# A change to a kernel

A Trainium2 kernel in raw Bass. Each change is traced through the code before it is run; then its result is given, and at the end why.

## The inputs

From the reference program:

~~~python
D_MODEL = 1024
BATCH = 1
SEQ = 256
DEPTH = 1
CHUNK = 64
CONV_CH = D_MODEL
CONV_K = 31
D_INNER = 2 * D_MODEL
HEAD_DIM = 64
N_HEADS = D_INNER // HEAD_DIM
N_GROUPS = 8
HEADS_PER_GROUP = N_HEADS // N_GROUPS
D_STATE = 128
SSM_CONV_K = 4
XBC_CH = D_INNER + 2 * N_GROUPS * D_STATE
FFN_HIDDEN = ((8 * D_MODEL // 3 + 255) // 256) * 256
RMS_EPS = 1e-6
LN_EPS = 1e-5
OFF_Z = 2 * CONV_CH
OFF_XBC = OFF_Z + D_INNER
OFF_DT = OFF_XBC + XBC_CH
OFF_GATE = OFF_DT + N_HEADS
IN_COLS = OFF_GATE + 2 * D_MODEL
LRU_HEADS = 16
LRU_HEAD_DIM = 64
D_LRU = LRU_HEADS * LRU_HEAD_DIM
SC_GROUPS = 8
SC_GROUP_DIM = 64
D_SC = SC_GROUPS * SC_GROUP_DIM
D_MIX = D_LRU + D_SC
D_IN = 2 * D_LRU + 3 * D_SC
LRU_CONV_WIDTH = 4
SC_CONV_WIDTH = 3
RG_C = 8.0
D_FF = 3 * D_MODEL
FFN_CONV_WIDTH = 3
EPS = 1e-6
_drawn_inputs = setup_inputs
def setup_inputs(seed=0):
    out = dict(first_inputs(seed))
    for name, value in second_inputs(seed + 1).items():
        if name != "x":
            out[name + "_2"] = value
    return out
def setup_inputs(seed=0):
    import zlib
    import numpy as np
    out = dict(_drawn_inputs(seed))
    spreads = {}
    factors = {'gate_b': 8.0,
     'glu_b': 4.783,
     'conv_ln_b': 5.726,
     'conv_pw_b': 3.452,
     'ssm_conv_b': 2.689,
     'norm1_g_2': 5.926,
     'lru_conv_b_2': 27.568,
     'lru_ba_2': 64.0,
     'lru_bx_2': 64.0,
     'norm2_g_2': 46.376,
     'final_g_2': 7.493}
    for name, (base, spread) in spreads.items():
        noise = np.random.default_rng([zlib.crc32(name.encode()), seed]).standard_normal(out[name].shape)
        drawn = base * np.exp(spread * noise) if base else spread * noise
        out[name] = jnp.asarray(drawn.astype(out[name].dtype))
    for name, factor in factors.items():
        out[name] = (out[name] * factor).astype(out[name].dtype)
    return out
~~~

## The kernel

This version passes the check below. Parts that the changes do not touch are left out, as marked.

~~~python
from contextlib import ExitStack
import numpy as np
import concourse.bass as bass
from concourse import mybir
F32 = mybir.dt.float32
F32R = mybir.dt.float32r
ALU = mybir.AluOpType
ACT = mybir.ActivationFunctionType
P = 128
T = 256
D = 1024
KD = D // P
TT = T // P
PIECE = 8 * P
RING = 8
# ... lines 16 to 23 left out
HPG = HEADS // GROUPS
HD = 64
D_INNER = 2 * D
SSM_K = 4
FFN = 2816
KF = FFN // P
# ... lines 30 to 32 left out
LRU_K = 4
# ... lines 34 to 36 left out
FFN_K = 3
# ... lines 38 to 52 left out
UP1 = MIX0 + KD
DOWN1 = UP1 + 2 * KF
LRUX0 = DOWN1 + KF
# ... lines 56 to 62 left out
NATIVE = frozenset(GLU_NATIVE) | frozenset([LOOP0 + 8 * i + n for i in range(GROUPS - 1) for n in OUT_AT]) | frozenset(range(TAIL0, PW0))
LOW_AT = (1, 4, 7)
LOW = [LOOP0 + 8 * i + n for i in range(GROUPS - 1) for n in LOW_AT if LOOP0 + 8 * i + n < GATES0 + LEAD]
# ... lines 66 to 71 stand in the diff
          ("ffn_pre_g", KD), ("ffn_post_g", KD), ("norm1_g_2", KD), ("lru_conv_w_2", KD * LRU_K),
          ("lru_conv_b_2", KD), ("lru_ba_2", KD), ("lru_bx_2", KD), ("lru_lambda_2", KD),
          ("sc_conv_w_2", KSC * SC_K), ("norm2_g_2", KD), ("ffn_conv_w_2", 2 * KF2 * FFN_K),
# ... lines 75 to 103 left out
def split_order(p, turn=0):
    return sum(q not in NATIVE and q not in LOW for q in range(p)) + 1 + (6 - len(LOW_AT) if p < GATES0 else 8) * turn
# ... lines 106 to 110 left out
        self.sem, self.n, self.turn = sem, 0, None
    def value(self):
        return self.n if self.turn is None else self.n + self.per * self.turn
    def up(self, instruction):
        instruction.then_inc(self.sem, 1)
        self.n += 1
        return self.value()
# ... lines 118 to 122 left out
def hybrid_kernel(nc, x_in, weights, params_in, w_dt, lru_w, consts, out):
    cs_dram = nc.dram_tensor("cs_dram", [HEADS + HPG, T], F32).ap()
    stack = ExitStack()
    with stack:
        def sb(name, shape, dt=F32, scope=stack):
            return scope.enter_context(nc.sbuf_tensor(name, shape, dt))
        def sem(name):
            return stack.enter_context(nc.semaphore(name))
        raw = sb("raw", [P, RING, PIECE])
        w_hi = sb("w_hi", [P, RING, PIECE], F32R)
        w_lo = sb("w_lo", [P, RING, PIECE], F32R)
        x = sb("x", [P, KD, T])
        h = sb("h", [P, KD, 2 * T], F32R)
        h_lo, h_hi = h[:, :, 0:T], h[:, :, T:2 * T]
        par = sb("par", [P, NPAR])
# ... lines 138 to 147 stand in the diff
        ident = cst[:, 0:P]
        ones = cst[:, P:2 * P]
        mask = cst[:, 2 * P:5 * P]
        s1 = ExitStack()
        v = sb("v", [P, KD, PAD + T], scope=s1)
        acc = sb("acc", [P, KD, T], scope=s1)
        s1.close()
        s2 = ExitStack()
# ... lines 156 to 160 left out
        m_wide = sb("m_wide", [P, KD, T])
# ... lines 162 to 180 left out
        ysum = sb("ysum", [P, TT], scope=s3)
        s3.close()
        s4 = ExitStack()
# ... lines 184 to 189 stand in the diff
        a_t = sb("a_t", [P, KD, T], scope=s5)
        th = sb("th", [P, KD, T], scope=s5)
        bd = sb("bd", [P, KD, 2, P], scope=s5)
        sc = sb("sc", [P, KSC, T], scope=s5)
        lru = sb("lru", [P, KD, T], scope=s5)
        sc_sum = sb("sc_sum", [P, T], scope=s5)
        u2 = sb("u2", [P, 2, LRU_K - 1 + T], scope=s5)
        bias_x = sb("bias_x", [P, KD], scope=s5)
        s5.close()
# ... lines 199 to 206 left out
        rs, rs2 = mean[:, :], sq_sum[:, 1, :]
        A = [stack.enter_context(nc.psum_tensor(f"A{i}", [P, 512], F32)) for i in range(4)]
        B = stack.enter_context(nc.psum_tensor("B", [P, 4, 512], F32))
        sums = A[3][:, 0:TT]
        rstd = A[3][:, T:2 * T]
# ... lines 212 to 225 left out
        UP1_BANKS = [A[n][:, 0:T] for n in range(4)] + [B[:, n, 0:T] for n in (1, 2, 0, 3)]
        UP2_BANKS = [B[:, n, 0:T] for n in range(3)] + [A[0][:, 0:T], B[:, 3, 0:T]] + [A[n][:, 0:T] for n in (1, 2, 3)]
        weighted_hi, weighted_lo = hid_hi[:, 2 * KD:3 * KD, :], hid_lo[:, 2 * KD:3 * KD, :]
        early_up = m_wide[:, 0:4, :]
        UP1_WIDE = [A[n][:, :] for n in range(4)] + [B[:, n, :] for n in (1, 2, 0, 3)]
        up1_sums, up1_rstd = B[:, 3, 0:TT], B[:, 3, T:2 * T]
        DVE_OUT = 6
        pool_rstd = B[:, 2, T:2 * T]
        DOWN_BANKS = [B[:, n, :] for n in (1, 2, 0, 3)] + [A[n][:, :] for n in range(4)]
        down_sums, down_rstd = B[:, 1, 0:TT], B[:, 1, T:2 * T]
# ... lines 236 to 241 stand in the diff
            return A[2][:, (c % 2) * T:(c % 2 + 1) * T]
        def sc_bank(n):
# ... lines 244 to 250 left out
        hi_ready, lo_ready, pieces_done = sem("hi_ready"), sem("lo_ready"), sem("pieces_done")
# ... lines 252 to 257 left out
        act_steps, dve_steps, pool_steps = sem("act_steps"), sem("dve_steps"), sem("pool_steps")
        dt_raw_ready, dt_raw_used, cs_ready, tok_psum, scale_read = (
            sem("dt_raw_ready"), sem("dt_raw_used"), sem("cs_ready"), sem("tok_psum"), sem("scale_read"))
        gates_ready, rs_ready, rs2_ready, scaled = sem("gates_ready"), sem("rs_ready"), sem("rs2_ready"), sem("scaled")
# ... lines 262 to 270 left out
        m_copied = sem("m_copied")
# ... lines 272 to 275 left out
        copied, xp_ready, bd_ready, bd_drained, a_ready, m2_ready, mult_ready, gelu_ready = (
            sem("copied"), sem("xp_ready"), sem("bd_ready"), sem("bd_drained"), sem("a_ready"), sem("m2_ready"),
# ... lines 278 to 282 left out
        out_ready, stored = sem("out_ready"), sem("stored")
        half_copied, up_half = sem("half_copied"), sem("up_half")
        output_done = sem("output_done")
# ... lines 286 to 291 stand in the diff
            return par[:, bass.ds(c + AT[name], 1)]
        block = stack.enter_context(nc.Block())
        @block.sync
        def _(sp_):
# ... lines 296 to 298 left out
            def load_first_piece(half_w, landed):
                at = slice(half_w * PIECE // 2, (half_w + 1) * PIECE // 2)
                sp_.dma_start(raw[:, 0, at], weights[0, :, 0, at]).then_inc(landed, 16)
# ... lines 302 to 308 left out
            for p, src in enumerate(stream_order()):
# ... lines 310 to 313 left out
                if p >= RING:
                    if p - RING in NATIVE:
                        sp_.wait_ge(pieces_done, p - RING + 1)
                    elif p - RING in LOW:
                        sp_.wait_ge(low_added[(p - RING - LOOP0) % RING], 16 * low_turn(p - RING))
                    else:
                        sp_.wait_ge(lo_ready, split_order(p - RING))
# ... lines 321 to 325 left out
            for c in range(0, DVE_OUT, 2):
                sp_.wait_ge(out_ready, c // 2 + 1)
                sp_.dma_start(out[:, c:c + 2, :], m_wide[:, c:c + 2, :]).then_inc(stored, 16)
            sp_.wait_ge(stored, 16 * (DVE_OUT // 2 + KD - DVE_OUT))
        @block.gpsimd
        def _(pool):
# ... lines 332 to 337 left out
            def rsqrt(n):
                pool.wait_ge(mean_ready, n)
                nc.gpsimd.tensor_tensor(scale[:, :], moment[:, :], half[:, :], ALU.pow).then_inc(scale_ready, 1)
            rsqrt(1)
            pool.wait_ge(const_loaded, 16)
            nc.gpsimd.tensor_tensor(stack_of[:, :], ident[:, 0:HEADS], ident[:, HEADS:2 * HEADS], ALU.add).then_inc(pool_steps, 1)
            for q in range(2, 4):
                pool.wait_ge(pool_steps, q - 1)
                nc.gpsimd.tensor_tensor(stack_of[:, :], stack_of[:, :], ident[:, q * HEADS:(q + 1) * HEADS],
                                        ALU.add).then_inc(pool_steps if q == 2 else stack_ready, 1)
# ... lines 348 to 366 left out
        def _(pe):
            mm = nc.tensor.matmul
            def tile(slot, j, hi, lo, dst, first, last, free=False):
                wh = w_hi[:, slot, j * P:(j + 1) * P]
                wl = w_lo[:, slot, j * P:(j + 1) * P]
                mm(dst, wh, lo, start=first, stop=False, skip_group_check=free)
                mm(dst, wh, hi, start=False, stop=False, skip_group_check=free)
                return mm(dst, wl, hi, start=False, stop=last, skip_group_check=free)
            def native_loaded(p, turn=0):
                pe.wait_ge(loaded[p % RING], 16 * (p // RING + 1) + 16 * turn)
            def native_piece(p, dst, operand, ready=None):
# ... lines 378 to 382 left out
                ins.then_inc(pieces_done, 1)
            def chunk_piece(p, turn, dst, hi, lo, operand=None):
                if p in LOW:
                    pe.wait_ge(low_added[(p - LOOP0) % RING], 16 * low_turn(p) + 16 * turn)
                else:
                    pe.wait_ge(lo_ready, split_order(p, turn))
# ... lines 389 to 392 left out
                ins.then_inc(pieces_done, 1)
            def wide_piece(p, turn, bank):
                pe.wait_ge(lo_ready, split_order(p, turn))
                for k in range(KD):
                    mm(bank, w_hi[:, p % RING, k * P:(k + 1) * P], h[:, k, :], start=k == 0, stop=False,
                       skip_group_check=True)
                    ins = mm(bank[:, 0:T], w_lo[:, p % RING, k * P:(k + 1) * P], h_hi[:, k, :], start=False,
                             stop=k == KD - 1, skip_group_check=True)
                ins.then_inc(pieces_done, 1)
# ... lines 402 to 404 left out
            def two_pieces(p, bank0, bank1, hi, lo, ready, n):
                pe.wait_ge(lo_ready, split_order(p + 1))
                for k in range(KD):
                    pe.wait_ge(ready, n + k + 1)
                    for j, bank in enumerate((bank0, bank1)):
                        ins = tile((p + j) % RING, k, hi[:, k, :], lo[:, k, :], bank, k == 0, k == KD - 1)
                        if k == KD - 1:
                            ins.then_inc(pieces_done, 1)
            def residual_sums(summed_n, squares_n, norm_bank):
                pe.wait_ge(squares_summed, summed_n)
                for t in range(TT):
                    mm(norm_bank[:, t:t + 1], sq_sum[:, 0, t * P:(t + 1) * P], ones[:, 0:1], start=t == 0, stop=False,
                       skip_group_check=True)
                pe.wait_ge(squares_ready, squares_n + KD)
                for t in range(TT):
                    ins = mm(norm_bank[:, t:t + 1], sq_wide[:, KD - 1, t * P:(t + 1) * P], ones[:, 0:1], start=False,
                             stop=True, skip_group_check=True)
                ins.then_inc(sums_ready, 1)
            def spread_residual(summed_n, norm_n, squares_n, bank, after=8, norm_bank=A[3]):
                residual_sums(summed_n, squares_n, norm_bank)
# ... lines 425 to 441 stand in the diff
                chunk_piece(p + 4, 0, banks[4], h_hi, h_lo)
                spread_scale(norm_n, norm_bank)
                chunk_piece(p + 5, 0, banks[5], h_hi, h_lo)
            def summed_squares(n, bank=A[3]):
                pe.wait_ge(squares_summed, n)
                for t in range(TT):
                    ins = mm(bank[:, t:t + 1], sq_sum[:, 0, t * P:(t + 1) * P], ones[:, 0:1], start=True, stop=True)
                ins.then_inc(sums_ready, 1)
            def spread_scale(n, bank=A[3]):
                pe.wait_ge(scale_ready, n)
                for t in range(TT):
                    ins = nc.tensor.transpose(bank[:, T + t * P:T + (t + 1) * P], scale[:, t:t + 1].to_broadcast([P, P]), ident)
                ins.then_inc(rstd_ready, 1)
            def stay_clocked(bank, n):
                for _ in range(n):
                    mm(bank, zero[:, :], zero[:, :].unsqueeze(1).to_broadcast([P, 4, P]), start=True, stop=True,
                       skip_group_check=True)
# ... lines 459 to 467 left out
            ins.then_inc(pieces_done, 1)
# ... lines 469 to 477 left out
            ins.then_inc(pieces_done, 1)
# ... lines 479 to 483 left out
            for c in range(1, KD):
                for j in range(2):
                    if c >= 2:
                        pe.wait_ge(pairs_drained, c - 1)
                    p, dst = GLU0 + 2 * c + j, A[2 * (c % 2) + j][:, 0:T]
# ... lines 489 to 492 left out
                    if p == GLU0 + 5:
                        pe.wait_ge(stack_ready, 1)
                        pe.wait_ge(dt_scaled, 1)
                        mm(B[0:HEADS, 1, 0:T], stack_of[:, :], dt_parts, start=True, stop=True).then_inc(dt_raw_ready, 1)
# ... lines 497 to 532 left out
            def y_products(g):
                pe.wait_ge(m_ready, g + 1)
                for r in range(HPG):
                    rows = slice(HD * (r % 2), HD * (r % 2) + HD)
                    at = (r // 2) * T
# ... lines 538 to 549 left out
            def out_piece(p, turn, g, c, between=None):
                native_loaded(p, turn)
                pe.wait_ge(scale_read, g + 2)
                for m in range(KD):
                    if between is not None and m == KD // 2:
                        y_transposes(between)
                    ins = mm(acc_out(m), raw[:, p % RING, m * P:(m + 1) * P], yn[:, c, :], start=False, stop=False,
                             skip_group_check=True)
                ins.then_inc(pieces_done, 1)
# ... lines 559 to 599 left out
            two_pieces(MIX0, ring_bank(72), ring_bank(73), h_hi, h_lo, operand_ready, KD)
            for m in range(2, KD):
                if m < 3:
                    pe.wait_ge(mix_drained, KD - 2 + m)
# ... lines 604 to 610 stand in the diff
            chunk_piece(UP1 + 7, 0, UP1_BANKS[7], h_hi, h_lo)
            def ring_pair(j, turn):
                pe.wait_ge(staged, turn * 4 + (STAGED_FFN1 + j - 3))
                for half_ in range(2):
                    wide_piece(UP1 + 2 * j + half_, turn, UP1_WIDE[2 * (j % 4) + half_])
# ... lines 616 to 618 left out
            for j in range(UP1_TURNS * 4, KF):
                ring_pair(j, 0)
            def down_tile(slot, j, k, m, first, last):
# ... lines 622 to 625 left out
                return mm(DOWN_BANKS[m][:, 0:T], w_lo[:, slot, j * P:(j + 1) * P], hid_hi[:, k, :], start=False, stop=last,
                          skip_group_check=True)
            def down_turns(p, turns, operand, drained_by_now, drained_n):
                for n in range(turns * KD):
                    i, m = n // KD, n % KD
                    pe.wait_ge(lo_ready, split_order(p + n))
# ... lines 632 to 637 left out
                    ins.then_inc(pieces_done, 1)
            done1 = 3 * KD
            down_turns(DOWN1, 2, done1, staged, STAGED_FFN1 + KF - 3)
            for n in range(DOWN1_REST * KD):
                p = DOWN1 + 2 * KD + n // 8
                m, k = n // DOWN1_REST, n % DOWN1_REST
                if n % 8 == 0:
                    pe.wait_ge(lo_ready, split_order(p))
                if m == 0:
                    pe.wait_ge(operand_ready, done1 + 2 * KD + k + 1)
                ins = down_tile(p % RING, n % 8, 2 * KD + k, m, False, k == DOWN1_REST - 1)
                if n % 8 == 7:
# ... lines 650 to 656 stand in the diff
                if c == 0:
                    pe.wait_ge(lru_w_loaded, 48)
                    pe.wait_ge(copied, 3)
# ... lines 660 to 662 left out
                for q in (c, c + 1):
                    for rows, gate_rows, input_rows in ((lo, lo, hi), (hi, hi, lo)):
                        mm(gate_bank(q)[gate_rows], bd[rows, q, 0, rows], xp[rows, q, 0:T], start=True, stop=True)
# ... lines 666 to 673 left out
            for n in range(3 * KSC):
                if n < 6:
                    pe.wait_ge(copied, n + 3 if n else 1)
# ... lines 677 to 682 left out
            for c in range(KD):
# ... lines 684 to 687 left out
                elif c >= 4:
                    pe.wait_ge(scaled, KF + c - 3)
                chunk_piece(LRUG0 + c, 0, GATE_BANKS[c % 4], h_hi, h_lo)
            ops += KD
            for n in range(KSC * KD):
                p = OUT2 + n // 8
                m, k = n // KSC, n % KSC
                if n % 8 == 0:
                    pe.wait_ge(lo_ready, split_order(p))
# ... lines 697 to 699 left out
                if n % 8 == 7:
                    ins.then_inc(pieces_done, 1)
            for m in range(KD):
                p = OUT2 + KSC + m
                pe.wait_ge(lo_ready, split_order(p))
# ... lines 705 to 710 left out
                ins.then_inc(pieces_done, 1)
# ... lines 712 to 751 left out
        def _(act):
# ... lines 753 to 815 left out
            def load_csrow(g):
                at = slice(g * HPG, (g + 1) * HPG) if isinstance(g, int) else bass.ds(g * HPG, HPG)
# ... lines 818 to 827 left out
            def first_taps(g, js=range(4)):
                act.wait_ge(drained, drained_by(g, 3))
                dyn = not isinstance(g, int)
                for j in js:
                    at = (g * 4 + j) * SSM_K + SSM_K - 1
# ... lines 833 to 897 left out
            def first_turn():
# ... lines 899 to 901 left out
                for n in range(6 + EARLY):
# ... lines 903 to 909 left out
                    if n in TURN_GATE:
                        drain_gate(TURN_GATE.index(n), n, p)
                    else:
                        drain_input(TURN_IN.index(n), n, p, 0)
# ... lines 914 to 927 left out
            def conv_operand(c):
                act.wait_ge(conv_norm, c + 1)
                F(acc[:, c, :], acc[:, c, :], ACT.Silu, bias=col("conv_ln_b", c)).then_inc(conv_operand_ready, 1)
                act.wait_ge(conv_operand_ready, c + 1)
                F(conv_hi[:, c, :], acc[:, c, :], ACT.Copy).then_inc(conv_high, 1)
            for n in range(2 * KD - EARLY):
                p = GATES0 + GATE_AT[n]
                drain_gate(EARLY + n, EARLY + n, p, ACT.Sigmoid if EARLY + n >= KD else ACT.Identity)
# ... lines 936 to 952 left out
            def mixed_high(m):
                act.wait_ge(mixed_ready, m + 1)
                F(h_hi[:, m, :], mixed[:, m, :], ACT.Copy).then_inc(stage_hi, 1)
# ... lines 956 to 958 left out
                    mixed_high(m - 2)
            mixed_high(KD - 2)
            mixed_high(KD - 1)
# ... lines 962 to 971 stand in the diff
                        split_hi(p + LEAD)
                    act.wait_ge(x_new, n + c + 1)
# ... lines 974 to 976 left out
            def scaled_operand(n, gain, norm_n, scale_of_token, ahead):
                for c in range(KD):
                    act.wait_ge(x_new, n + c + 1)
                    F(h_hi[:, c, :], x[:, c, :], ACT.Identity, scale=col(gain, c)).then_inc(stage_hi, 1)
# ... lines 981 to 983 left out
                act.wait_ge(rstd_ready, norm_n)
                F(rs, scale_of_token, ACT.Copy).then_inc(rs_ready, 1)
            scaled_operand(0, "ffn_pre_g", 12, up1_rstd, range(UP1 + LEAD, UP1 + UP_LEAD))
            def ffn_pair(p, turn, n, dst):
                act.wait_ge(scaled, n - (STAGED_FFN1 - 1))
                F(stage2[:, (p // 2) % 2, :], stage2[:, (p // 2) % 2, :], ACT.Silu).then_inc(gate_ready, 1)
                split_hi(p + 1 + UP_LEAD, turn)
                act.wait_ge(staged, n + 1)
                F(dst, stage[:, (p // 2) % 2, :], ACT.Copy).then_inc(stage_hi, 1)
            def ffn_wide_pair(j, i, n, dst):
                p = UP1 + 2 * j
                for half_ in range(2):
                    act.wait_ge(pieces_done, p + half_ + 1 + 8 * i)
# ... lines 997 to 1000 left out
                    if half_ == 0:
                        act.wait_ge(scaled, n - (STAGED_FFN1 - 1))
                        F(stage2[:, j % 2, :], stage2[:, j % 2, :], ACT.Silu).then_inc(gate_ready, 1)
                act.wait_ge(staged, n + 1)
                F(dst, stage[:, j % 2, :], ACT.Copy).then_inc(stage_hi, 1)
            split_hi(UP1 + UP_LEAD)
            for j in range(4):
                ffn_pair(UP1 + 2 * j, 0, staged_n + j, hid_hi[:, j, :])
                if j < 3:
                    split_hi(UP1 + 2 * j + 2 + UP_LEAD)
# ... lines 1011 to 1014 left out
            for j in range(4 * UP1_TURNS, KF):
                ffn_wide_pair(j, 0, staged_n + j, hid_hi[:, j, :])
            staged_n += KF
# ... lines 1018 to 1023 stand in the diff
            for m in range(KD):
                if m == 0:
                    split_rest_hi(0)
                if ends_piece(m):
                    act.wait_ge(pieces_done, down1_done(m))
                else:
                    act.wait_ge(output_done, outputs_ended(m))
                if m == KD - 1:
                    copy_and_square(DOWN_BANKS[m][:, 0:T], m_wide[:, m, :], sq_wide[:, m, 0:T])
                else:
                    F(m_wide[:, m, :], DOWN_BANKS[m][:, T:2 * T], ACT.Copy).then_inc(half_copied, 1)
                    if m:
# ... lines 1036 to 1041 stand in the diff
            act.dma_start(bias_x[HD:P, :], params_in[0:HD, at]).then_inc(lru_w_loaded, 16)
            scaled_operand(KD, "norm1_g_2", 14, rstd, range(LRUX0 + LEAD, LRUX0 + LRU_LEAD))
            def lru_first_tap(c):
                act.wait_ge(copied, c + 1)
                F(xp[:, c, 0:T], u2[:, c % 2, LRU_K - 1:], ACT.Identity, scale=col("lru_conv_w_2", c * LRU_K + LRU_K - 1),
                  bias=col("lru_conv_b_2", c)).then_inc(lru_tap, 1)
# ... lines 1048 to 1073 left out
            F(th[:, :, :], th[:, :, :], ACT.Sqrt, scale=-1.0).then_inc(mult_ready, 1)
            for c in range(KD):
                act.wait_ge(scaled, KF + c + 1)
                F(stage2[:, c % 2, :], stage2[:, c % 2, :], ACT.Gelu_apprx_tanh).then_inc(gelu_ready, 1)
# ... lines 1078 to 1082 left out
            act.wait_ge(pieces_done, OUT2)
            for c in range(KD):
                act.wait_ge(lru_ready, c + 1)
                F(h_hi[:, c, :], lru[:, c, :], ACT.Copy).then_inc(stage_hi, 1)
            for c in range(KD):
# ... lines 1088 to 1091 left out
                F(weighted_hi[:, c, :], x[:, c, :], ACT.Identity, scale=col("norm2_g_2", c)).then_inc(stage_hi, 1)
# ... lines 1093 to 1099 left out
            def hid2_high(n, b):
                act.wait_ge(staged, n + (staged_n + 1))
                at = slice(n, n + 1) if isinstance(n, int) else bass.ds(n, 1)
# ... lines 1103 to 1106 left out
            def ffn2_pair(j, i, first=False, early=False):
# ... lines 1108 to 1110 left out
                for half_ in range(2):
# ... lines 1112 to 1117 left out
                    at = n * (2 * FFN_K) + (half_ * FFN_K + 2)
# ... lines 1119 to 1148 left out
        def _(dve):
            V = nc.vector
            own = Count(dve_steps)
            def after(value):
                dve.wait_ge(dve_steps, value)
# ... lines 1154 to 1165 left out
            def taps(c, ks, bias=None, start=None):
# ... lines 1167 to 1173 left out
                parts = (part[:, 0], part[:, 1])
                last = [None, None] if start else [own.value()] * 2
                for n, k in enumerate(ks):
                    dst = parts[n % 2]
# ... lines 1178 to 1303 left out
            def conv_inputs(g, js):
                dyn = not isinstance(g, int)
                def w(j, k):
                    at = (g * 4 + j) * SSM_K + k
# ... lines 1308 to 1464 left out
            for c in range(KD):
                V.tensor_tensor(acc[:, c, :], acc[:, c, :], mean[:, :], ALU.subtract).then_inc(centred, 1)
# ... lines 1467 to 1471 left out
            for c in range(KD + 2):
# ... lines 1473 to 1475 left out
                if c >= 2:
                    dve.wait_ge(conv_high, c - 1)
                    V.tensor_tensor(conv_lo[:, c - 2, :], acc[:, c - 2, :], conv_hi[:, c - 2, :].bitcast(F32),
                                    ALU.subtract).then_inc(conv_low, 1)
            split_lo(PW0 + 5)
            dve.wait_ge(pieces_done, PW0)
# ... lines 1482 to 1485 left out
            for m in range(KD + 2):
                if m < KD:
                    dve.wait_ge(pieces_done, PW0 + m + 1)
# ... lines 1489 to 1491 left out
                    V.scalar_tensor_tensor(stage2[:, m % 2, :], A[(64 + m) % 3][:, 0:T], col("conv_pw_b", m),
                                           gates[:, m, :], ALU.add, ALU.mult).then_inc(mix_drained, 1)
                if 1 <= m <= KD:
                    after(own.value() - (m < KD))
                    dve.wait_ge(mix_drained, m)
                    V.tensor_tensor(mixed[:, m - 1, :], stage[:, (m - 1) % 2, :], stage2[:, (m - 1) % 2, :],
                                    ALU.add).then_inc(mixed_ready, 1)
                if m < KD:
                    split_lo(PW0 + m + LEAD)
# ... lines 1501 to 1506 stand in the diff
                last = []
                for c in range(KD + 2):
                    if c < KD:
                        dve.wait_ge(m_copied, copied_n + c + 1)
                        last.append(own.up(V.scalar_tensor_tensor(m_wide[:, c, :], m_wide[:, c, :], col(gain, c),
                                                                  rstd, ALU.mult, ALU.mult)))
                    for k in (0,) if c == 0 else range(max(c - 1, 1), min(c, KD)):
                        after(last[k])
                        V.tensor_tensor(x[:, k, :], x[:, k, :], m_wide[:, k, :], ALU.add).then_inc(x_new, 1)
                    if c >= 2:
                        dve.wait_ge(stage_hi, hi_n + c - 1)
                        V.scalar_tensor_tensor(h_lo[:, c - 2, :], x[:, c - 2, :], col(next_gain, c - 2),
                                               h_hi[:, c - 2, :].bitcast(F32), ALU.mult,
                                               ALU.subtract).then_inc(operand_ready, 1)
            def normed_operand(norm_n, gain, hi_n):
                dve.wait_ge(rstd_ready, norm_n)
                for k in range(KD + 2):
                    if k >= 2:
                        operand_low(hi_n + k - 2, staging(k - 2), h_hi[:, k - 2, :], h_lo[:, k - 2, :])
                    if k < KD:
                        if k >= 4:
                            dve.wait_ge(operand_ready, hi_n + k - 3)
                        V.scalar_tensor_tensor(staging(k), x[:, k, :], col(gain, k), rstd, ALU.mult,
                                               ALU.mult).then_inc(staged, 1)
            for c in range(KD):
# ... lines 1532 to 1540 stand in the diff
            moment_of(13, D, RMS_EPS, up1_sums).then_inc(mean_ready, 1)
            hi_n += KD
            def lru_rates():
# ... lines 1544 to 1547 left out
                n = own.up(V.tensor_scalar(sp[:, 2, :], col("lru_lambda_2", 0, KD), -1.0, 0.0, ALU.mult, ALU.max))
                after(n)
                n = own.up(V.tensor_tensor(sp[:, 3, :], sp[:, 2, :], sp[:, 6, :], ALU.add))
                after(n)
                V.tensor_scalar(sp[:, 7, :], sp[:, 3, :], -RG_C, None, ALU.mult).then_inc(c_ready, 1)
            def ffn_pair(p, turn, pair, hi, lo):
                b = (p // 2) % 2
# ... lines 1555 to 1561 stand in the diff
                n = own.up(V.tensor_tensor(stage[:, b, :], banks[1], rs, ALU.mult))
                after(n)
                dve.wait_ge(gate_ready, pair + (KD + 1))
                V.tensor_tensor(stage[:, b, :], stage2[:, b, :], stage[:, b, :], ALU.mult).then_inc(staged, 1)
                split_lo(p + 1 + UP_LEAD, turn)
                dve.wait_ge(stage_hi, pair + (hi_n + 1))
                V.tensor_tensor(lo, stage[:, b, :], hi.bitcast(F32), ALU.subtract).then_inc(operand_ready, 1)
            def ffn_wide_pair(j, turn, pair, hi, lo):
                p, b = UP1 + 2 * j, j % 2
                for half_ in range(2):
                    dve.wait_ge(up_half, pair * 2 + (half_ - 7))
                    whole = own.up(V.tensor_tensor(stage3[:, half_, :], UP1_WIDE[2 * (j % 4) + half_][:, 0:T],
                                                   stage3[:, half_, :], ALU.add))
                    if half_ == 0:
                        dve.wait_ge(staged, pair + (STAGED_FFN1 - 1))
                        after(whole)
                        V.tensor_tensor(stage2[:, b, :], stage3[:, 0, :], rs, ALU.mult).then_inc(scaled, 1)
                        split_lo(p + UP_LEAD, turn)
                    else:
                        dve.wait_ge(operand_ready, pair + (hi_n - 1))
# ... lines 1582 to 1584 left out
                dve.wait_ge(gate_ready, pair + (KD + 1))
                V.tensor_tensor(stage[:, b, :], stage2[:, b, :], stage[:, b, :], ALU.mult).then_inc(staged, 1)
                split_lo(p + 1 + UP_LEAD, turn)
                dve.wait_ge(stage_hi, pair + (hi_n + 1))
                V.tensor_tensor(lo, stage[:, b, :], hi.bitcast(F32), ALU.subtract).then_inc(operand_ready, 1)
# ... lines 1590 to 1592 left out
            with dve.Fori(1, UP1_TURNS) as i:
                own.enter(i - 1, 12)
                for j in range(4):
                    at = bass.ds(i * 4 + j, 1)
                    ffn_wide_pair(j, i, i * 4 + j, hid_hi[:, at, :].rearrange("p a t -> p (a t)"),
                                  hid_lo[:, at, :].rearrange("p a t -> p (a t)"))
                own.leave(UP1_TURNS - 1)
            for j in range(4 * UP1_TURNS, KF):
                ffn_wide_pair(j, 0, j, hid_hi[:, j, :], hid_lo[:, j, :])
            hi_n += KF
            staged_n += KF
            def split_rest_lo(c):
# ... lines 1605 to 1610 stand in the diff
                V.tensor_tensor(m_wide[:, c, :], m_wide[:, c, :], DOWN_BANKS[c][:, 0:T], ALU.add).then_inc(m_copied, 1)
                if c:
# ... lines 1613 to 1620 stand in the diff
            moment_of(15, D, RMS_EPS).then_inc(mean_ready, 1)
            for p in range(LRUX0 + LEAD + 2, LRUX0 + LRU_LEAD):
                split_lo(p)
            hi_n += KD
            after(own.up(V.memset(u2[:, :, 0:LRU_K - 1], 0.0)))
            dve.wait_ge(rs_ready, 2)
            def lru_input(c):
# ... lines 1628 to 1634 stand in the diff
                    if k:
                        after(n)
                    ins = V.scalar_tensor_tensor(xp[:, c, 0:T], u2[:, c % 2, k:k + T], col("lru_conv_w_2", c * LRU_K + k),
                                                 xp[:, c, 0:T], ALU.mult, ALU.add)
                    if k < LRU_K - 2:
# ... lines 1640 to 1655 left out
            for n_ in range(3 * KSC):
                k, j = n_ // 3, n_ % 3
                if j == 0:
                    dve.wait_ge(pieces_done, SC0 + n_ + 1)
                    if k >= 2:
                        dve.wait_ge(sc_ready, k - 1)
                    V.tensor_tensor(stage2[:, k % 2, :], sc_bank(n_), rs2, ALU.mult).then_inc(sc_copied, 1)
                if n_ >= 2:
                    split_lo(SC0 + n_ + LRU_LEAD - 2)
                if j == 1:
                    dve.wait_ge(sc_copied, k + 1)
                    dve.wait_ge(pieces_done, SC0 + n_ + 1)
# ... lines 1668 to 1683 left out
                if j == 2:
                    dve.wait_ge(pieces_done, SC0 + n_ + 1)
                    after(n)
                    V.tensor_tensor(sc[:, k, :], sc_sum[:, :], sc_bank(n_), ALU.mult).then_inc(sc_ready, 1)
# ... lines 1688 to 1762 left out
            def hid2_low(n, b):
                dve.wait_ge(stage_hi, n + (hi_n + 1))
                at = slice(n, n + 1) if isinstance(n, int) else bass.ds(n, 1)
# ... lines 1766 to 1768 left out
            def ffn2_pair(j, i, first=False, early=False):
# ... lines 1770 to 1773 left out
                for k, half_ in ((1, 0), (1, 1), (0, 0), (0, 1)):
# ... lines 1775 to 1779 left out
                    at = n * (2 * FFN_K) + (half_ * FFN_K + k)
# ... lines 1781 to 1898 left out
def kernel(**inputs):
# ... lines 1900 to 1902 left out
    at = 2 * D + D_INNER + 2 * D_INNER
# ... lines 1904 to 1926 left out
~~~

## The check

Each version is built for the chip and then run in the instruction-level simulator with its race detector on. The run must end, and the outputs must be finite and agree with the reference within bounds. A version can fail by a data race, a semaphore race, a deadlock, NaN or inf, wrong values, a read of memory that it has not written, or a refusal by the build. The simulator fills memory that was never written with NaN and refuses most reads of bytes that still belong to an earlier tile.

## Change 1, to the kernel above

~~~diff
--- before.py
+++ after.py
@@ -66,6 +66,7 @@
 UP1_TURNS = 2 * KF // RING
 UP2_TURNS = 2 * KF2 // RING
 DOWN1_REST = KF - 2 * KD
+APART = (1, 2, 3, 4, 5)
 PARAMS = [("mix_pre_g", KD), ("glu_b", 2 * KD), ("conv_dw_w", KD * CONV_K), ("conv_dw_b", KD),
           ("conv_ln_g", KD), ("conv_ln_b", KD), ("conv_pw_b", KD), ("ssm_conv_w", 32 * SSM_K),
           ("ssm_conv_b", 32), ("d_skip", 16), ("ssm_norm_g", 16), ("gate_b", 2 * KD), ("mix_post_g", KD),
@@ -138,10 +139,14 @@
         cst = sb("cst", [P, 5 * P])
         half = sb("half", [P, TT])
         zero = sb("zero", [P, P], F32R)
+        gains = sb("gains", [P, 2, KD])
         mean = sb("mean", [P, T])
         sq_sum = sb("sq_sum", [P, 2, T])
         moment = sb("moment", [P, TT])
         scale = sb("scale", [P, TT])
+        s0a = ExitStack()
+        m_stage = sb("m_stage", [P, 2 * T], F32R, s0a)
+        s0a.close()
         stage = sb("stage", [P, 2, T])
         stage2 = sb("stage2", [P, 2, T])
         sp = sb("sp", [P, 8, KD])
@@ -184,6 +189,7 @@
         hid = sb("hid", [P, KF2, 2 * T], F32R, s4)
         hid_lo, hid_hi = hid[:, :, 0:T], hid[:, :, T:2 * T]
         stage3 = sb("stage3", [P, 2, T], scope=s4)
+        m_apart = sb("m_apart", [P, len(APART) - 2, 2 * T], F32R, s4)
         s4.close()
         s5 = ExitStack()
         ig = sb("ig", [P, KD, T], scope=s5)
@@ -236,6 +242,11 @@
         LRU_BANKS = [A[n][:, 0:T] for n in range(3)] + [B[:, n, 0:T] for n in range(4)] + [A[3][:, 0:T]]
         SC_BANKS = [A[0][:, 0:T]] + [B[:, n, 0:T] for n in range(4)] + [A[3][:, 0:T]]
         GATE_BANKS = [A[n][:, 0:T] for n in (1, 2, 0, 3)]
+        mix_x = {k: hid[:, KD + k, :] for k in APART}
+        mix_m = {k: hid[:, 2 * KD + k, :] for k in APART}
+        down_x = {k: h[:, k, :] for k in APART}
+        down_m = {k: m_apart[:, i - 2, :] if i > 1 else m_stage[:, :] if i else hid[:, KF, :] for i, k in enumerate(APART)}
+        mix_apart, down_apart = B[:, 0, 0:T], B[:, 3, 0:T]
         def gate_bank(c):
             return A[1][:, (c % 2) * T:(c % 2 + 1) * T]
         def input_bank(c):
@@ -286,6 +297,9 @@
         early_scaled = sem("early_scaled")
         weighted, pool_out = sem("weighted"), sem("pool_out")
         last_scale = sem("last_scale")
+        gains_ready, x_high, x_low, m_high, m_low = (
+            sem("gains_ready"), sem("x_high"), sem("x_low"), sem("m_high"), sem("m_low"))
+        m_products, m_scaled, apart_added = sem("m_products"), sem("m_scaled"), sem("apart_added")
         def col(name, c, n=1):
             return par[:, AT[name] + c:AT[name] + c + n]
         def dcol(name, c):
@@ -425,17 +439,33 @@
                 stay_clocked(bank, 4)
                 spread_scale(norm_n, norm_bank)
                 stay_clocked(bank, after)
+            def apart_residual(p, n, bank, evacuated, summed_n, norm_n, squares_n, norm_bank, xs, ms, apart):
+                pe.wait_ge(lo_ready, split_order(p))
+                pe.wait_ge(x_low, n * len(APART))
+                pe.wait_ge(m_copied, evacuated)
+                for i, k in enumerate(APART):
+                    if i == 2:
+                        residual_sums(summed_n, squares_n, norm_bank)
+                    tile(p % RING, k, xs[k][:, T:], xs[k][:, 0:T], bank, i == 0, False, True)
+                spread_scale(norm_n, norm_bank)
+                pe.wait_ge(m_low, n * len(APART))
+                for k in APART:
+                    ins = tile(p % RING, k, ms[k][:, T:], ms[k][:, 0:T], apart, k == APART[0], k == APART[-1], True)
+                ins.then_inc(m_products, 1)
             def scaled_four(p, operand, summed_n, norm_n, banks, norm_bank):
                 pe.wait_ge(lo_ready, split_order(p + 3))
                 for k in range(KD):
                     at = slice(k * P, (k + 1) * P)
                     pe.wait_ge(stage_hi, operand + k + 1)
-                    for j in range(4):
-                        mm(banks[j], w_hi[:, (p + j) % RING, at], h_hi[:, k, :], start=k == 0, stop=False)
-                        mm(banks[j], w_lo[:, (p + j) % RING, at], h_hi[:, k, :], start=False, stop=False)
+                    for j in range(k in APART, 4):
+                        mm(banks[j], w_hi[:, (p + j) % RING, at], h_hi[:, k, :], start=k == 0 and j > 0, stop=False,
+                           skip_group_check=True)
+                        mm(banks[j], w_lo[:, (p + j) % RING, at], h_hi[:, k, :], start=False, stop=False,
+                           skip_group_check=True)
                     pe.wait_ge(operand_ready, operand + k + 1)
-                    for j in range(4):
-                        ins = mm(banks[j], w_hi[:, (p + j) % RING, at], h_lo[:, k, :], start=False, stop=k == KD - 1)
+                    for j in range(k in APART, 4):
+                        ins = mm(banks[j], w_hi[:, (p + j) % RING, at], h_lo[:, k, :], start=False, stop=k == KD - 1,
+                                 skip_group_check=True)
                         if k == KD - 1:
                             ins.then_inc(pieces_done, 1)
                 summed_squares(summed_n, norm_bank)
@@ -604,7 +634,7 @@
                 else:
                     pe.wait_ge(m_copied, m - 2)
                 chunk_piece(MIX0 + m, 0, ring_bank(72 + m), h_hi, h_lo)
-            spread_residual(3, 11, 2 * KD, B[:, 0, :], norm_bank=B[:, 3, :])
+            apart_residual(UP1, 1, UP1_BANKS[0], KD - 1, 3, 11, 2 * KD, B[:, 3, :], mix_x, mix_m, mix_apart)
             scaled_four(UP1, 2 * KD, 4, 12, UP1_BANKS, B[:, 3, :])
             chunk_piece(UP1 + 6, 0, UP1_BANKS[6], h_hi, h_lo)
             pe.wait_ge(rs_ready, 1)
@@ -650,7 +680,7 @@
                     ins.then_inc(pieces_done, 1)
                 elif k == DOWN1_REST - 1:
                     ins.then_inc(output_done, 1)
-            spread_residual(5, 13, 4 * KD, B[:, 2, :], norm_bank=B[:, 1, :])
+            apart_residual(LRUX0, 2, LRU_BANKS[0], KD + 5, 5, 13, 4 * KD, B[:, 1, :], down_x, down_m, down_apart)
             ops = done1 + KF
             def block_gates(c):
                 pe.wait_ge(xp_ready, c + 2)
@@ -962,10 +992,20 @@
             def copy_and_square(src, dst_copy, dst_square):
                 F(dst_square, src, ACT.Square).then_inc(squares_ready, 1)
                 F(dst_copy, src, ACT.Copy).then_inc(m_copied, 1)
+            def x_part(k, gain, parts):
+                F(parts[k][:, T:], x[:, k, :], ACT.Identity, scale=col(gain, k)).then_inc(x_high, 1)
+            def m_part(k, n, parts):
+                act.wait_ge(gains_ready, n + 1)
+                act.wait_ge(m_copied, n * KD + k + 1)
+                F(parts[k][:, T:], m_wide[:, k, :], ACT.Identity, scale=gains[:, n, k:k + 1]).then_inc(m_high, 1)
             for m in range(KD):
                 split_hi(MIX0 + m + LEAD)
+                if m < len(APART):
+                    x_part(APART[m], "ffn_pre_g", mix_x)
                 act.wait_ge(pieces_done, MIX0 + m + 1)
                 copy_and_square(A[(72 + m) % 3][:, 0:T], m_wide[:, m, :], sq_wide[:, m, 0:T])
+                if m in APART:
+                    m_part(m, 0, mix_m)
             def residual_squares(n, first=0, end=0):
                 for c in range(KD):
                     for p in splits_before(c, out2_done, first, end - 1):
@@ -1018,6 +1058,9 @@
             n = own.up(F(sp[:, 0, :], col("lru_lambda_2", 0, KD), ACT.Abs))
             act.wait_ge(act_steps, n)
             F(sp[:, 1, :], sp[:, 0, :], ACT.Exp, scale=-1.0).then_inc(sp_exp, 1)
+            act.wait_ge(pieces_done, DOWN1)
+            for k in APART:
+                x_part(k, "norm1_g_2", down_x)
             def split_rest_hi(m):
                 for p in splits_before(m, down1_done, DOWN1 + UP_LEAD - LEAD, LRUX0):
                     split_hi(p + LEAD)
@@ -1036,6 +1079,8 @@
                         split_rest_hi(m)
                     act.wait_ge(m_copied, KD + m + 1)
                     F(sq_wide[:, m, 0:T], m_wide[:, m, :], ACT.Square).then_inc(squares_ready, 1)
+                    if m in APART:
+                        m_part(m, 1, down_m)
             act.dma_start(bd[:, :, :, :], lru_w).then_inc(lru_w_loaded, 16)
             at = slice(AT["lru_bx_2"], AT["lru_bx_2"] + KD)
             act.dma_start(bias_x[0:HD, :], params_in[HD:P, at]).then_inc(lru_w_loaded, 16)
@@ -1501,6 +1546,24 @@
                 if m >= 2:
                     operand_low(hi_n + m - 2, mixed[:, m - 2, :], h_hi[:, m - 2, :], h_lo[:, m - 2, :])
             hi_n += KD
+            def x_part_low(k, i, n, gain, parts):
+                dve.wait_ge(x_high, n * len(APART) + i + 1)
+                V.scalar_tensor_tensor(parts[k][:, 0:T], x[:, k, :], col(gain, k), parts[k][:, T:].bitcast(F32),
+                                       ALU.mult, ALU.subtract).then_inc(x_low, 1)
+            def m_part_low(k, n, parts):
+                dve.wait_ge(m_high, n * len(APART) + APART.index(k) + 1)
+                V.scalar_tensor_tensor(parts[k][:, 0:T], m_wide[:, k, :], gains[:, n, k:k + 1],
+                                       parts[k][:, T:].bitcast(F32), ALU.mult, ALU.subtract).then_inc(m_low, 1)
+            def m_products_scaled(n, dst, rstd, apart):
+                after(own.up(V.tensor_copy(dst, rstd)))
+                dve.wait_ge(m_products, n)
+                V.tensor_tensor(dst, apart, dst, ALU.mult).then_inc(m_scaled, 1)
+            def add_apart(n, dst, bank):
+                dve.wait_ge(m_scaled, n)
+                V.tensor_tensor(dst, bank, dst, ALU.add).then_inc(apart_added, 1)
+                dve.wait_ge(apart_added, n)
+            V.tensor_tensor(gains[:, 0, :], col("mix_post_g", 0, KD), col("ffn_pre_g", 0, KD), ALU.mult).then_inc(gains_ready, 1)
+            V.tensor_tensor(gains[:, 1, :], col("ffn_post_g", 0, KD), col("norm1_g_2", 0, KD), ALU.mult).then_inc(gains_ready, 1)
             def residual_scaled(sums_n, norm_n, gain, next_gain, hi_n, copied_n, sums, rstd):
                 moment_of(sums_n, D, RMS_EPS, sums).then_inc(mean_ready, 1)
                 dve.wait_ge(rstd_ready, norm_n)
@@ -1532,9 +1595,14 @@
                 split_lo(MIX0 + c + LEAD)
                 if c < KD - 2:
                     add_square(sq_wide, 2 * KD, c)
+                if c < len(APART):
+                    x_part_low(APART[c], c, 0, "ffn_pre_g", mix_x)
                 if c == KD - 2:
                     add_next_to_last(sq_wide, 2 * KD)
+                if c - 1 in APART:
+                    m_part_low(c - 1, 0, mix_m)
             residual_scaled(12, 11, "mix_post_g", "ffn_pre_g", hi_n, 0, up1_sums, up1_rstd)
+            m_products_scaled(1, stage3[:, 0, :], up1_rstd, mix_apart)
             sum_squares(sq_wide, 3 * KD)
             for p in range(UP1 + LEAD, UP1 + UP_LEAD):
                 split_lo(p)
@@ -1555,7 +1623,9 @@
                 banks = UP1_BANKS[(p - UP1) % 8:(p - UP1) % 8 + 2]
                 dve.wait_ge(pieces_done, p + 1 + 8 * turn)
                 dve.wait_ge(staged, pair + (STAGED_FFN1 - 1))
-                V.tensor_tensor(stage2[:, b, :], banks[0], rs, ALU.mult).then_inc(scaled, 1)
+                if pair == 0:
+                    add_apart(1, stage3[:, 0, :], banks[0])
+                V.tensor_tensor(stage2[:, b, :], stage3[:, 0, :] if pair == 0 else banks[0], rs, ALU.mult).then_inc(scaled, 1)
                 split_lo(p + UP_LEAD, turn)
                 dve.wait_ge(pieces_done, p + 2 + 8 * turn)
                 dve.wait_ge(operand_ready, pair + (hi_n - 1))
@@ -1605,6 +1675,8 @@
                 for p in splits_before(c, down1_done, DOWN1 + UP_LEAD - LEAD, LRUX0):
                     split_lo(p + LEAD)
             split_rest_lo(0)
+            for i, k in enumerate(APART):
+                x_part_low(k, i, 1, "norm1_g_2", down_x)
             lru_rates()
             for c in range(KD - 1):
                 dve.wait_ge(half_copied, c + 1)
@@ -1613,8 +1685,11 @@
                     add_square(sq_wide, 4 * KD, c - 1)
                 if c:
                     split_rest_lo(c)
+                if c - 1 in APART:
+                    m_part_low(c - 1, 1, down_m)
             add_next_to_last(sq_wide, 4 * KD)
             residual_scaled(14, 13, "ffn_post_g", "norm1_g_2", hi_n, KD, down_sums, down_rstd)
+            m_products_scaled(2, sc_sum[:, :], down_rstd, down_apart)
             sum_squares(sq_wide, 5 * KD)
             for p in range(LRUX0 + LEAD, LRUX0 + LEAD + 2):
                 split_lo(p)
@@ -1628,7 +1703,10 @@
                 dve.wait_ge(pieces_done, LRUX0 + c + 1)
                 if c >= 2:
                     dve.wait_ge(xp_ready, c - 1)
-                V.tensor_tensor(u2[:, c % 2, LRU_K - 1:], LRU_BANKS[c], rs, ALU.mult).then_inc(copied, 1)
+                if c == 0:
+                    add_apart(2, sc_sum[:, :], LRU_BANKS[0])
+                V.tensor_tensor(u2[:, c % 2, LRU_K - 1:], LRU_BANKS[c] if c else sc_sum[:, :], rs,
+                                ALU.mult).then_inc(copied, 1)
             def lru_conv(c):
                 dve.wait_ge(lru_tap, c + 1)
                 for k in range(LRU_K - 1):
~~~

### Trace

1. Hunks in order.
   - `APART = (1, 2, 3, 4, 5)` is added.
   - `gains` [P,2,8] (64 B) is added. `m_stage` [P,512] (2048 B) goes in scope s0a, which closes before `stage`. `m_apart` [P,3,512] goes in s4.
   - Views: `mix_x` is hid[9..13], `mix_m` is hid[17..21], and `down_x` is h[1..5]. `down_m` is hid[22], m_stage and m_apart[0..2]. The two "apart" banks are B bank 0 and B bank 3.
   - Eight semaphores are added.
   - PE: `apart_residual` replaces `spread_residual` twice, and `scaled_four` skips bank 0 for k in APART.
   - ACT: `x_part` and `m_part` at both sites.
   - DVE: the low parts, the gains, `m_products_scaled`, and `add_apart` ahead of UP1 pair 0 and LRU input 0.

2. Arithmetic of the split. The next operand is g2·(x + m·g1·rstd). Bank 0 receives W·(g2·x_old) for k=1..5, and W·(g1·g2·m) goes to the apart bank. The DVE multiplies the apart bank by rstd per token and adds bank 0. For k=0, 6 and 7, `range(k in APART, 4)` starts at j=0, so bank 0 gets the new x. Each k is counted once, and `rs` multiplies the total afterwards. The algebra holds.

3. Do the start flags lose a partial sum? Bank 0 (A[0]) is started by `i == 0` in the x tiles. In `scaled_four`, `start=k == 0 and j > 0` leaves it unstarted, so it accumulates. Banks 1 to 3 start at k=0. `residual_sums` writes B[:,3] at the first site and B[:,1] at the second, neither of them bank A[0]. The apart group starts in B bank 0 at the first site and B bank 3 at the second, each a separate bank from its norm bank. Nothing is cleared early.

4. Are the banks evacuated? At the mix, A[0] holds m=0, 3, 6 ((72+m)%3), and the wait is `m_copied` ≥ 7, so m=6 is copied. At the down site the wait is 13, so c=0..4 are copied. `DOWN_BANKS[3]` is B bank 3 and `DOWN_BANKS[4]` is A[0], both covered. These close on the `pe.wait_ge(m_copied, evacuated)` line.

5. Is x still old when the parts are read? ACT increments `x_high` five times per site. The DVE waits n*5+i+1 (1..5, then 6..10) before its low reads. The DVE itself writes x later, in `residual_scaled`, behind its wait on `rstd_ready`, whose chain starts at the DVE's own `mean_ready`, so both engines' reads precede it. The same chain holds for m_wide: ACT reads it, then `m_high`, then `m_part_low`, then the DVE overwrites it. `gains[:, n]` is guarded by `gains_ready` ≥ n+1. The PE waits `x_low` and `m_low` at 5 and 10, which match the increments.

6. `down_x` lives in h. ACT writes it after `pieces_done` ≥ DOWN1, when every UP1 reader of h is finished. Its high half is overwritten by `scaled_operand` after `x_new`, its low half by the DVE in `residual_scaled`, hence both after `rstd_ready` 13. That comes from transposes issued behind the x tiles, and the Trainium skill's TensorE page states that matmuls complete in program order. Safe.

7. `m_stage` shares bytes with `stage`, 2048 B each. The FFN1 reads of stage end before the last `operand_ready`, which the down products wait for, and ACT writes m_stage only after `m_copied` ≥ 11. The next visible stage uses come after the `m_products` wait. This one is ordered too.

8. `down_m[1]` is hid[:,22,:]. Byte layout from the s4 base: each hid row is 512·4 = 2048 B, so row 22 spans 45056..47104, with its low half at 45056..46080. The s5 base is the same address, since s4 closes first and `ig` is the first tensor. Sizes in order: ig 8192, a_t 8192, th 8192, bd 8·2·128·4 = 8192, sc 4·1024 = 4096, lru 8192. The sum is 45056. So `sc_sum` spans 45056..46080, exactly the low half of hid row 22, and `u2` begins on its high half. KSC is 4 from D_SC=512.

9. Who touches those bytes at the second site? `m_part_low(1, 1, down_m)` writes the low half. The PE reads it in `tile(p % RING, k, ms[k][:, T:], ms[k][:, 0:T], apart, ...)` for k=1, whose first matmul takes `lo` as the moving operand. The completion signal is `ins.then_inc(m_products, 1)`, on the last tile only.

10. The DVE runs `m_products_scaled(2, sc_sum[:, :], down_rstd, down_apart)`. Its first line is `after(own.up(V.tensor_copy(dst, rstd)))`, which writes sc_sum. Only the next line is `dve.wait_ge(m_products, n)`. Does an earlier wait order the copy behind the PE read? `residual_scaled` waits `rstd_ready` 13, raised by `spread_scale`, which the PE issues before the m tiles. Its other printed waits are `m_copied` (ACT or DVE progress), its own counter, and `stage_hi`. The printed ACT lines behind `stage_hi` wait for `x_new`, a DVE signal. None of these carries completion of the m tiles. The next PE signals, `m_products` and the LRUX pieces, come after them. The copy and the PE's read of down_m[1] low are therefore unordered: a write after read across engines.

11. How close in time? The DVE first does 8 scalings, 8 adds and 8 low parts, so the PE has probably read the bytes and values may be right. The race detector looks at ordering, and elapsed time supplies none. ACT lines 981 to 983 are left out. Splits there for pieces up to LRUX0+LRU_LEAD would depend on earlier ring pieces.

12. The first site for comparison: dst is stage3[:,0], at 49152 in s4, beyond hid row 23, and `mix_m` rows end at 21. No overlap. The later `u2` memset and `copied` write follow the `m_products` wait, so the high half is safe.

13. PSUM on the DVE: the copy reads down_rstd in B bank 1, and the PE meanwhile writes B bank 3. `dst, apart` has one PSUM input. Both are legal. `add_apart` runs after the piece's `pieces_done`, with one PSUM source.

14. One more place: `x_part(1)` at mix m=0 writes hid[9] possibly before the last `operand_low` reads of `mixed`. Where mixed lies is left out, so nothing is concluded.

15. Weighing. Flags, counts and algebra hold, and no wait cycle appears. The defect that follows from printed lines is the copy of rstd into sc_sum over the low half of hid row 22 while the PE's m tiles may still read it. It is unordered on every schedule. The forecast is a data race reported at the second residual. What doubt remains is whether the allocator reuses the scope base exactly as summed.

Verdict before the run: it fails with a data race (chance of passing: 12 in 100).

### Result

The version failed with a data race.

~~~text
RaceCondition: Single-core race (core 0)
WRITE(sc_sum) without proper synchronization with prior op READ(hid) which is PE instruction #3741, but this WRITE is only synchronized with PE instructions through #3740.
Prior Instruction I-3574 :  PE Matmult wait:S[m_low]>=10 out=[dt.float32@B_set+1536:[[2048, 128], [1, 256]]] in=[dt.float32r@hid_set+11264:[[12288, 128], [1, 256]], dt.float32r@w_hi_set+2176:[[8192, 128], [1, 128]]] start_tensor_calc=True stop_tensor_calc=False tile_size=(128, 128) tile_position=(0, 0) 
Current Instruction I-9302 : DVE TensorCopy out=[dt.float32@sc_sum_set:[[256, 128], [1, 256]]] in=[dt.float32@B_set+768:[[2048, 128], [1, 256]]]  update:S[dve_steps]++1
~~~

## Trying a fix

Step 10 found this fault. The prior READ is PE #3741 at `hid` element 11264 = 22·512, the low half of `down_m[1]`; the WRITE is the `tensor_copy` into `sc_sum`, synchronized only through #3740. The copy needs the `m_products` wait in front of it.

~~~diff
--- before.py
+++ after.py
@@ -1556,6 +1556,6 @@
                                        parts[k][:, T:].bitcast(F32), ALU.mult, ALU.subtract).then_inc(m_low, 1)
             def m_products_scaled(n, dst, rstd, apart):
+                dve.wait_ge(m_products, n)
                 after(own.up(V.tensor_copy(dst, rstd)))
-                dve.wait_ge(m_products, n)
                 V.tensor_tensor(dst, apart, dst, ALU.mult).then_inc(m_scaled, 1)
             def add_apart(n, dst, bank):
~~~

`m_products` rises on the last m tile, and matmuls complete in order, so the copy follows every read of hid row 22. The PE needs only `m_low`, `scale_ready` and earlier signals for those tiles, so no cycle appears. No count or space changes. The copied rstd bank stays protected by `squares_summed`, raised after this helper. What remains is a fault hidden behind the first, in the LRU part that the failing run may not have reached. Chance of passing: 86 in 100.

The patched version passed the check.

The simulator run confirms that the moved wait cures the reported race; the patched version was not run on a chip. It gives up the overlap of the `rstd` copy with the m tiles. The helper serves both sites, so the first also waits, although `stage3` and `mix_m` share no bytes there; no run tested that site alone. The run of the patched version reported no other fault.

## Why change 1 failed

A write by one engine over bytes whose old value another engine reads must be ordered after that read, by a signal or a chain of signals raised after it. The Trainium skill's page "Trainium Architecture — The Big Picture" calls the engines independent processors that synchronize only through semaphores. Before the change nothing read hid row 22 at this residual, and the printed uses of `sc_sum` came later. On a chip an early copy would feed rstd into the product: a real hazard, though the DVE's earlier work makes it unlikely in time.

The trace in hindsight. The forecast was right, and by the real cause. Steps 8 to 10 decided it, and they hold.

The doubt in step 15, whether the allocator reuses the scope base as summed, is settled: the message names `sc_sum` against `hid`. Step 11 rested in part on left-out lines about ring splits, and step 10 on the unprinted `moment_of`; the message confirms that nothing there orders the copy. Step 14, on where `mixed` lies, stayed open on left-out lines; the patched version keeps that code and passes in the simulator.

To carry over. When a scratch tensor is reused as a new destination, add up the byte offsets of the scopes that share its base, and check that a wait, direct or through a chain of signals, orders the first write after the other engine's last read of those bytes, and not merely the use of the result.
